# A change to a kernel

A Trainium2 kernel in Tile. Each change is traced through the code before it is run; then its result is given, and at the end why.

## The inputs

From the reference program:

~~~python
D_MODEL = 1024
BATCH = 1
SEQ = 512
DEPTH = 2
N_EVEN = (DEPTH + 1) // 2
N_ODD = DEPTH // 2
EPS = 1e-6
GLA_HEADS = 4
GLA_DK = 64
GLA_DV = 128
GLA_RANK = 16
GLA_TAU = 16.0
GLA_CHUNK = 64
GLA_QK = GLA_HEADS * GLA_DK
GLA_V = GLA_HEADS * GLA_DV
SWA_HEADS = 8
SWA_KV_HEADS = 2
SWA_HEAD_DIM = 64
SWA_GROUP = SWA_HEADS // SWA_KV_HEADS
WINDOW = 128
SWA_BLOCK = 128
SWA_Q = SWA_HEADS * SWA_HEAD_DIM
SWA_KV = SWA_KV_HEADS * SWA_HEAD_DIM
N_BUCKETS = 32
MAX_DISTANCE = 128
IN_SPLITS = (GLA_QK, GLA_QK, GLA_V, GLA_V, GLA_RANK, SWA_Q, SWA_KV, SWA_KV)
IN_COLS = GLA_QK + GLA_QK + GLA_V + GLA_V + GLA_RANK + SWA_Q + SWA_KV + SWA_KV
MIX_OUT = GLA_V + SWA_Q
POOL_WINDOWS = (2, 4, 8, 16)
POOL_GROUP = D_MODEL // 4
D_FF = 4 * D_MODEL
kernel_name = "hybrid_gla_swa_pool_adaln"
_drawn_inputs = setup_inputs
def setup_inputs(seed: int = 0) -> dict:
    key = jax.random.key(seed)
    ks = jax.random.split(key, 17)
    f32 = jnp.float32
    nrm = lambda k, s: jax.random.normal(k, s, f32)
    return {
        "x": nrm(ks[0], (BATCH, SEQ, D_MODEL)),
        "c": nrm(ks[1], (BATCH, D_MODEL)),
        "norm_w": 1.0 + 0.05 * nrm(ks[2], (DEPTH, 2, D_MODEL)),
        "ada_w": nrm(ks[3], (DEPTH, 2, D_MODEL, 3 * D_MODEL)) * (0.5 * D_MODEL ** -0.5),
        "ada_b": 0.01 * nrm(ks[4], (DEPTH, 2, 3 * D_MODEL)),
        "attn_w_in": nrm(ks[5], (N_EVEN, D_MODEL, IN_COLS)) * D_MODEL ** -0.5,
        "gla_w_gate": nrm(ks[6], (N_EVEN, GLA_RANK, GLA_QK)) * GLA_RANK ** -0.5,
        "gla_b_gate": 0.1 * nrm(ks[7], (N_EVEN, GLA_QK)),
        "gla_norm_w": 1.0 + 0.05 * nrm(ks[8], (N_EVEN, GLA_DV)),
        "attn_sinks": 0.5 * nrm(ks[9], (N_EVEN, SWA_HEADS)),
        "attn_w_out": nrm(ks[10], (N_EVEN, MIX_OUT, D_MODEL)) * MIX_OUT ** -0.5,
        "rel_bias": 0.5 * nrm(ks[11], (N_BUCKETS, SWA_HEADS)),
        "pool_w": nrm(ks[12], (N_ODD, 4, POOL_GROUP, POOL_GROUP)) * POOL_GROUP ** -0.5,
        "pool_scale": 1.0 + 0.1 * nrm(ks[13], (N_ODD, D_MODEL)),
        "mlp_w1": nrm(ks[14], (DEPTH, D_MODEL, D_FF)) * D_MODEL ** -0.5,
        "mlp_w2": nrm(ks[15], (DEPTH, D_FF, D_MODEL)) * D_FF ** -0.5,
        "final_norm_w": 1.0 + 0.05 * nrm(ks[16], (D_MODEL,)),
    }
def setup_inputs(seed=0):
    import zlib
    import numpy as np
    out = dict(_drawn_inputs(seed))
    spreads = {}
    factors = {'gla_b_gate': 7.136,
     'gla_norm_w': 7.063,
     'attn_sinks': 8.0,
     'rel_bias': 2.931,
     'pool_scale': 3.237}
    for name, (base, spread) in spreads.items():
        noise = np.random.default_rng([zlib.crc32(name.encode()), seed]).standard_normal(out[name].shape)
        drawn = base * np.exp(spread * noise) if base else spread * noise
        out[name] = __import__('jax').numpy.asarray(drawn.astype(out[name].dtype))
    for name, factor in factors.items():
        out[name] = (out[name] * factor).astype(out[name].dtype)
    return out
~~~

## The kernel

This version passes the check below. Parts that the changes do not touch are left out, as marked.

~~~python
import math
from contextlib import ExitStack
import numpy as np
import concourse.bass as bass
import concourse.tile as tile
from concourse import mybir
from concourse.masks import make_identity
from concourse._compat import with_exitstack
F32 = mybir.dt.float32
F32R = mybir.dt.float32r
I32 = mybir.dt.int32
AF = mybir.ActivationFunctionType
ALU = mybir.AluOpType
AX = mybir.AxisListType
P = 128
T = 512
D = 1024
ND = D // P
NT = T // P
FF = 4096
FC = 512
NFC = FF // FC
EPS = 1e-6
LR = 384
RAW = 1024
HALF = T // 2
# ... lines 27 to 43 left out
def _bands():
    bands = np.zeros((P, 4, HALF), np.float32)
# ... lines 46 to 54 left out
class _InOrder:
    def __init__(self, tc, engine):
        self.tc, self.engine = tc, engine
# ... lines 58 to 61 left out
def trunk(ctx: ExitStack, tc: tile.TileContext, ins, out):
    nc = tc.nc
    V, S, G, TE = nc.vector, nc.scalar, nc.gpsimd, nc.tensor
    PSUM = bass.MemoryType.PSUM
    const = ctx.enter_context(tc.tile_pool(name="const", bufs=1))
    xpool = ctx.enter_context(tc.tile_pool(name="xpool", bufs=1))
    h_a = ctx.enter_context(tc.tile_pool(name="h_a", bufs=1))
    wraw = ctx.enter_context(tc.tile_pool(name="wraw", bufs=4))
    wsplit = ctx.enter_context(tc.tile_pool(name="wsplit", bufs=4))
# ... lines 71 to 73 left out
    ps_tp = ctx.enter_context(tc.tile_pool(name="ps_tp", bufs=1, space=PSUM))
# ... lines 75 to 77 left out
    def nm(s):
        uid[0] += 1
        return f"{s}_{uid[0]}"
    def mm_ps():
        return ps_mm.tile([P, 512], F32, tag="mm", name=nm("mm"))
    def sc_ps():
        return ps_sc.tile([P, 512], F32, tag="sc", name=nm("sc"))
    def tp_ps():
        return ps_tp.tile([P, 512], F32, tag="tp", name=nm("tp"))
    def po_ps():
        return ps_po.tile([P, 512], F32, tag="po", name=nm("po"))
    def ad_ps():
        return ps_ad.tile([P, 512], F32, tag="ad", name=nm("ad"))
    def wk(tag, shape, dt=F32, bufs=None):
        kw = {} if bufs is None else {"bufs": bufs}
        return work.tile(list(shape), dt, tag=tag, name=nm(tag), **kw)
    HALVES = (slice(0, HALF), slice(HALF, T))
    Q = _InOrder(tc, nc.sync)
    c_sb = const.tile([P, ND], F32, name="c_sb")
    Q.dma_start(c_sb, ins["c"][0].rearrange("(p k) -> p k", p=P))
    first = ExitStack()
    fpool = first.enter_context(tc.tile_pool(name="first", bufs=1))
    big = lambda name: fpool.tile([P, D], F32, tag="big", name=nm(name), bufs=14)
    wv00 = ins["ada_w"][0, 0].rearrange("(p k) n -> p k n", p=P)
    def ada_loads(j0, nj):
        w = nj * P
        kt_ = 1024 // (2 * w)
        tiles = []
        for k0 in range(0, ND, kt_):
            rv = big("adaw").rearrange("p (s k n) -> p s k n", s=2, k=kt_)
            for s in range(2):
                c0 = 1024 * s + j0 * P
                Q.dma_start(rv[:, s], wv00[:, k0 : k0 + kt_, c0 : c0 + w])
            tiles.append(rv)
        return tiles
    ada_first = ada_loads(0, 1)
    xin = [big("xin") for tb in range(NT)]
    for tb in range(NT):
        Q.dma_start(xin[tb], ins["x"][0, P * tb : P * tb + P, :])
    ident = const.tile([P, P], F32, name="ident")
    make_identity(nc, ident)
    rows = wk("acc", (P, T))
    rows_b, rows_v = rows[:, 0:P], rows[0:11, P : 2 * P]
    nc.scalar.dma_start(rows_b[0:96], ins["ada_b"].rearrange("l s (j p) -> (l s j) p", p=P))
    nc.scalar.dma_start(rows_b[96:P], ins["norm_w"].rearrange("l s (j p) -> (l s j) p", p=P))
    G.dma_start(rows_v[0:8], ins["pool_scale"].rearrange("l (j p) -> (l j) p", p=P))
    G.dma_start(rows_v[8:9], ins["gla_norm_w"])
    G.dma_start(rows_v[9:11], ins["gla_b_gate"].rearrange("l (j p) -> (l j) p", p=P))
    inv_d = const.tile([P, P], F32, name="inv_d")
    G.memset(inv_d, 1.0 / D)
    inv_v = const.tile([P, P], F32, name="inv_v")
    G.memset(inv_v, 1.0 / P)
    one_col = const.tile([P, 63], F32, name="one_col")
    G.memset(one_col, 0.0)
    G.memset(one_col[:, 31:32], 1.0)
    eps = const.tile([P, 1], F32, name="eps")
    G.memset(eps, EPS)
    S.preload_act_table_set("natural_log_exp_and_others")
    sc = const.tile([P, ND], F32, name="sc")
    ec = const.tile([P, ND], F32, name="ec")
    S.activation(ec, c_sb, AF.Exp, scale=-1.0)
    V.tensor_scalar(ec, ec, 1.0, None, op0=ALU.add)
    V.reciprocal(ec, ec)
    V.tensor_tensor(sc, c_sb, ec, op=ALU.mult)
    cols_b = const.tile([P, 96], F32, name="cols_b")
    cols_n = const.tile([P, 32], F32, name="cols_n")
    tp = tp_ps()[:, 0:P]
    TE.transpose(tp, rows_b, ident)
    S.copy(cols_b, tp[:, 0:96])
    V.tensor_scalar(cols_n, tp[:, 96:P], -0.5, None, op0=ALU.mult)
    cols_v = const.tile([P, 11], F32, name="cols_v")
    tp = po_ps()
    TE.transpose(tp[:, 0:11], rows_v, ident[0:11, 0:11])
    S.copy(cols_v, tp[:, 0:11])
    V.tensor_scalar(cols_v[:, 8:9], cols_v[:, 8:9], -0.5, None, op0=ALU.mult)
    gnw = cols_v[:, 8:9]
    bgate = lambda j: cols_v[:, 9 + j : 10 + j]
    x = [xpool.tile([P, T], F32, name=f"x{j}") for j in range(ND)]
    sqsum = {}
    def add_square(j, hf, n_, fast=False):
        new, xj = (lambda: wk("acc", (P, T))[:, 0:HALF]) if fast else (lambda: wk("sq", (P, HALF))), x[j][:, HALVES[hf]]
        if n_ == 0:
            sqsum[hf] = [wk("sqsum", (P, HALF))]
        elif n_ == 1 and fast:
            sqsum[hf].append(pp.tile([P, HALF], F32, tag="sqsum2", name=nm("sqsum2")))
        i = n_ % len(sqsum[hf])
        if n_ < len(sqsum[hf]) and (n_ == 0 or fast):
            S.activation(sqsum[hf][i], xj, AF.Square)
        else:
            sq = new()
            S.activation(sq, xj, AF.Square)
            e = V if i == 1 or n_ == ND - 1 else G
            e.tensor_tensor(sqsum[hf][i], sqsum[hf][i], sq, op=ALU.add)
        if n_ == ND - 1 and fast:
            V.tensor_tensor(sqsum[hf][0], sqsum[hf][0], sqsum[hf][1], op=ALU.add)
    def rsqrt2(ms, y0, u):
        S.activation(y0, ms, AF.Ln, bias=eps)
        S.activation(y0, y0, AF.Exp, scale=-0.5)
        S.activation(u, y0, AF.Square)
# ... lines 177 to 186 stand in the diff
            mods[l, s] = (const.tile([P, 24], F32, name=f"mod{l}{s}"), const.tile([P, ND], F32, name=f"amul{l}{s}"))
    ada_rows = const.tile([P, P], F32, name="ada_rows")
    G.memset(ada_rows, 0.0)
    def ada_sum(accs, m_view, b_view, n):
        ada_bias(ada_cross(accs, n), m_view, b_view)
    def ada_bias(ps, m_view, b_view):
        if len(m_view.shape) == 3:
            ps = ps.rearrange("p (s j) -> p s j", s=2)
        V.tensor_tensor(m_view, ps, b_view, op=ALU.add)
    def ada_cross(accs, n):
        ps = ad_ps()[:, 0:n]
        for j in range(n):
            for i, acc in enumerate(accs):
                TE.matmul(ps[:, j : j + 1], acc(j), one_col[:, 31:32], start=i == 0, stop=i == len(accs) - 1)
        return ps
    def ada_acc(acc, rv, sk, first):
        if first:
            V.tensor_scalar(acc, rv, sk, None, op0=ALU.mult)
        else:
            V.scalar_tensor_tensor(acc, rv, sk, acc, op0=ALU.mult, op1=ALU.add)
    def ada_cols(l, s, c0, share=1):
        mod, am = mods[l, s]
        acc = wk("acc", (P, T))
        wv = ins["ada_w"][l, s].rearrange("(p k) n -> p k n", p=P)
        for k0 in range(0, ND, 2):
            rt = wraw.tile([P, RAW], F32, tag="raw", name=nm("adaw"))
            rv = rt.rearrange("p (k n) -> p k n", k=2)
            nc.sync.dma_start(rv, wv[:, k0 : k0 + 2, c0 : c0 + 512])
            if k0 < ND - 2 * share:
                for k in range(2):
                    ada_acc(acc, rv[:, k], sc[:, k0 + k : k0 + k + 1], k0 + k == 0)
            else:
                for k in range(2):
                    S.mul(rv[:, k], rv[:, k], sc[:, k0 + k : k0 + k + 1])
                G.tensor_tensor(rv[:, 0], rv[:, 0], rv[:, 1], op=ALU.add)
                G.tensor_tensor(acc, acc, rv[:, 0], op=ALU.add)
        n_, o = c0 // 512, 8 * (2 * l + s)
        r = o + n_
        ps = ad_ps()[:, 0:P]
        for j in range(4):
            TE.matmul(ps[32 * j : 32 * j + 32], one_col[:, 31 - r : 63 - r], acc[:, j * P : (j + 1) * P],
                      start=True, stop=True)
        V.tensor_tensor(ada_rows, ada_rows, ps, op=ALU.add)
        if n_ == 5 or n_ == 3 and l == 0:
            n0 = 4 if l == 0 and n_ == 5 else 0
            ps = ad_ps()[:, 0 : 4 * (n_ + 1 - n0)]
            TE.matmul(ps, ada_rows, ident.rearrange("p (j c) -> p c j", c=32)[:, o + n0 : r + 1], start=True, stop=True)
            b0 = (l * 2 + s) * 24
            V.tensor_tensor(mod[:, 4 * n0 : 4 * n_ + 4], ps, cols_b[:, b0 + 4 * n0 : b0 + 4 * n_ + 4], op=ALU.add)
            if n0 == 0:
                b0 = (l * 2 + s) * 8
                V.scalar_tensor_tensor(am, mod[:, 8:16], 1.0, cols_n[:, b0 : b0 + 8], op0=ALU.add, op1=ALU.mult)
# ... lines 239 to 252 stand in the diff
        n = a * b
        rt = wraw.tile([P, RAW], F32, tag="raw", name=nm("w"))
        if parts == 1:
            nc.sync.dma_start(rt[:, :n].rearrange("p (a b) -> p a b", a=a), src)
        else:
            dst = rt[:, :n].rearrange("p (a c b) -> p a c b", a=a, c=parts)
            for i in range(parts):
                nc.sync.dma_start(dst[:, :, i], src[:, :, i])
        pool = wsplit
        if spare:
            turn[0] += 1
            if turn[0] % 6 >= 4:
                pool = spare[0]
        th = pool.tile([P, RAW], F32R, tag="wh", name=nm("wh"))
        tl = pool.tile([P, RAW], F32R, tag="wl", name=nm("wl"))
        S.copy(th[:, :n], rt[:, :n])
        lo.tensor_tensor(tl[:, :n], rt[:, :n], th[:, :n].bitcast(F32), op=ALU.subtract)
        return (
            th[:, :n].rearrange("p (a b) -> p a b", a=a),
            tl[:, :n].rearrange("p (a b) -> p a b", a=a),
        )
    def mm3(ps, wh, wl, ah, al, start, stop):
        TE.matmul(ps, wh, ah, start=start, stop=False)
        TE.matmul(ps, wh, al, start=False, stop=False)
        TE.matmul(ps, wl, ah, start=False, stop=stop)
    def x_update(j, ps, g, ts=slice(0, T)):
        V.scalar_tensor_tensor(x[j][:, ts], ps, g, x[j][:, ts], op0=ALU.mult, op1=ALU.add)
    def down_halves(tiles, ah, al, g, ks, between, squares=True):
        for hf, ts in enumerate(HALVES):
            for j in range(ND):
                ps = mm_ps()[:, 0:HALF]
                cs = slice(j % 2 * P, (j % 2 + 1) * P)
                wh, wl = tiles[j // 2]
                for i in range(ks):
                    mm3(ps, wh[:, i, cs], wl[:, i, cs], ah(i)[:, ts], al(i)[:, ts], i == 0, i == ks - 1)
                x_update(j, ps, g[:, j : j + 1], ts)
                if squares:
                    add_square(j, hf, j)
                else:
                    between(hf, j)
            if squares:
                between(hf)
    w_in = ins["attn_w_in"][0].rearrange("(k p) n -> p k n", p=P)
    late = ExitStack()
    mod00, am00 = mods[0, 0]
    hh, hl = new_h(h_a)
    V, S, G, TE = [_InOrder(tc, e) for e in (V, S, G, TE)]
    def w_loads(j0, nj):
        tiles = []
        for j in range(j0, j0 + nj):
            rt = big("w")
            Q.dma_start(rt[:, 0:768], w_in[:, j, 1552:2320])
            tiles.append(rt)
        return tiles
    def w_hi(raws):
        his = []
        for rt in raws:
            th = wsplit.tile([P, RAW], F32R, tag="wh", name=nm("wh"))
            S.copy(th[:, 0:768], rt[:, 0:768])
            his.append(th)
        return his
    def w_lo(raws, his):
        los = []
        for rt, th in zip(raws, his):
            tl = wsplit.tile([P, RAW], F32R, tag="wl", name=nm("wl"))
            G.tensor_tensor(tl[:, 0:768], rt[:, 0:768], th[:, 0:768].bitcast(F32), op=ALU.subtract)
            los.append(tl)
        return los
    def ada_on_dve(rvs, ks, acc, first):
        kt_ = ND // len(rvs)
        for k in ks:
            ada_acc(acc, rvs[k // kt_][:, :, k % kt_], sc[:, k : k + 1], first and k == ks[0])
    def ada_on_act(rvs, acc):
        for k in range(2):
            S.mul(rvs[0][:, :, k], rvs[0][:, :, k], sc[:, k : k + 1])
        G.tensor_tensor(acc, rvs[0][:, :, 0], rvs[0][:, :, 1], op=ALU.add)
    def ada_psum(nj, acc):
        return ada_cross([lambda j: acc[:, j // nj, j % nj * P : (j % nj + 1) * P]], 2 * nj)
    def ada_mod(j0, nj, ps):
        some = lambda t: t.rearrange("p (s j) -> p s j", s=2)[:, :, j0 : j0 + nj]
        ada_bias(ps, some(mod00[:, 0:16]), some(cols_b[:, 0:16]))
        js = slice(j0, j0 + nj)
        V.scalar_tensor_tensor(am00[:, js], mod00[:, 8 + j0 : 8 + j0 + nj], 1.0, cols_n[:, js],
                               op0=ALU.add, op1=ALU.mult)
    new_acc = lambda nj: wk("acc", (P, T))[:, : 2 * nj * P].rearrange("p (s n) -> p s n", s=2)
    acc = new_acc(1)
    ada_on_dve(ada_first, range(ND), acc, True)
# ... lines 340 to 342 left out
    rs00 = sc_ps()
    tps = [f() for f in (sc_ps, tp_ps, po_ps, mm_ps, mm_ps, mm_ps)]
    def x_in(tb, js):
        for j in js:
            TE.transpose(tps[j][:, tb * P : (tb + 1) * P], xin[tb][:, j * P : (j + 1) * P], ident)
    def rs_bcast(tb):
        TE.matmul(rs00[:, tb * P : (tb + 1) * P], ss[:, tb : tb + 1].broadcast_to([P, P]), ident, start=True, stop=True)
    def x_copy(j, e):
        e(x[j], tps[j])
    def rms_of(t0, t1, between=None):
        s_, y_ = ss[:, t0:t1], sy[:, t0:t1]
        V.tensor_scalar(s_, s_, 1.0 / D, EPS, op0=ALU.mult, op1=ALU.add)
        S.activation(y_, s_, AF.Ln)
        S.activation(y_, y_, AF.Exp, scale=-0.5)
        if between:
            between()
        V.tensor_tensor(s_, s_, y_, op=ALU.mult)
        V.tensor_tensor(s_, s_, y_, op=ALU.mult)
        V.scalar_tensor_tensor(s_, s_, 3.0, y_, op0=ALU.subtract, op1=ALU.mult)
    for tb in range(NT):
# ... lines 363 to 365 left out
        S.activation(sqx, xin[tb], AF.Square, accum_out=ss[:, tb : tb + 1])
# ... lines 367 to 369 left out
    for tb in range(NT):
# ... lines 371 to 375 left out
    def x_scaled(j):
        xr[j] = fpool.tile([P, T], F32, tag="xr", name=nm("xr"), bufs=4)
        V.tensor_tensor(xr[j], x[j], rs00, op=ALU.mult)
    def h_parts(j):
        S.activation(hh[j], xr[j], AF.Identity, bias=mod00[:, j : j + 1], scale=am00[:, j : j + 1])
        S.activation(xr[j], xr[j], AF.Identity, bias=mod00[:, j : j + 1], scale=am00[:, j : j + 1])
    def h_lo(j):
        G.tensor_tensor(hl[j], xr[j], hh[j].bitcast(F32), op=ALU.subtract)
# ... lines 384 to 391 left out
    def qkv(i, k_):
        j0, nj = stages[i]
        his, los = parts[i]
        for j in range(j0, j0 + nj):
            w, a = ((his, hh), (los, hh), (his, hl))[k_]
            for c in range(6):
                TE.matmul(qkv_ps[c], w[j - j0][:, c * P : (c + 1) * P], a[j], start=j == 0 and k_ == 0,
                          stop=j == ND - 1 and k_ == 2)
# ... lines 400 to 409 left out
        for tb in range(NT):
# ... lines 411 to 414 left out
    for i, (j0, nj) in enumerate(stages):
        js = range(j0, j0 + nj)
# ... lines 417 to 452 left out
    V, S, G, TE = nc.vector, nc.scalar, nc.gpsimd, nc.tensor
    first.close()
    with ExitStack() as st:
        gp_ = st.enter_context(tc.tile_pool(name="gla", bufs=1))
        gw = st.enter_context(tc.tile_pool(name="gla_w", bufs=2))
        swa_stack = ExitStack()
        sp = swa_stack.enter_context(tc.tile_pool(name="swa", bufs=1, side="right"))
# ... lines 460 to 475 left out
        G.affine_select(out=caus, in_=caus, compare_op=ALU.is_ge, fill=0.0, base=0,
                        pattern=[[0, 2], [1, P]], channel_multiplier=-1)
# ... lines 478 to 484 left out
        bias = [sp.tile([P, 4, 256], F32, name=f"bias{i}") for i in range(2)]
# ... lines 486 to 509 left out
        tp = tp_ps()
        for tb in range(NT):
# ... lines 512 to 515 left out
        def swa(n, kv):
            lo = 0 if n else 128
# ... lines 518 to 557 left out
        def proj(tiles, c0, m=P):
            ps = mm_ps()
            for k in range(ND):
                wh, wl, kk = tiles[k]
                mm3(ps[0:m], wh[:, kk, c0 : c0 + m], wl[:, kk, c0 : c0 + m], hh[k], hl[k], k == 0, k == ND - 1)
            return ps
        def load_cols(c0, n, per):
            by = []
            for k0 in range(0, ND, per):
                wh, wl = load_w(w_in[:, k0 : k0 + per, c0 : c0 + n], per, n, lo=G)
                by += [(wh, wl, i) for i in range(per)]
            return by
        def load_w_pair(i):
            by = []
            for k0 in (0, 4):
                src = w_in[:, k0 : k0 + 4, 0:512].rearrange("p k (b n) -> p k b n", b=2)
                wh, wl = load_w(src[:, :, :, i * P : (i + 1) * P], 4, 256, 2, lo=G)
# ... lines 575 to 583 left out
        def gates():
# ... lines 585 to 588 left out
            for i in range(2):
# ... lines 590 to 598 left out
                for c in range(8):
                    cs = slice(64 * c, 64 * c + 64)
# ... lines 601 to 613 left out
        def k_end(i):
            e = gw.tile([P, T], F32, tag="ga", name=nm("ke"))
            V.tensor_tensor(e.rearrange("p (n c) -> p n c", c=64), kt[i].rearrange("p (n c) -> p n c", c=64),
                            dec[i].unsqueeze(2).broadcast_to([P, 8, 64]), op=ALU.mult)
            tp = mm_ps()
            for tb in range(NT):
                TE.transpose(tp[:, tb * P : (tb + 1) * P], e[:, tb * P : (tb + 1) * P], ident)
            S.copy(kn[:, :, i * P : (i + 1) * P], tp.rearrange("p (a b) -> p a b", a=NT))
        def v_block(half, tbs):
            if tbs[0] == 0:
                wt["v"] = load_cols(512 + 256 * half, 256, 4)
            ps2 = mm_ps()
            for n_, tb in enumerate(tbs):
                ps = ps2[:, 256 * n_ : 256 * n_ + 256]
                for k in range(ND):
                    wh, wl, kk = wt["v"][k]
                    ah, al = hh[k][:, tb * P : (tb + 1) * P], hl[k][:, tb * P : (tb + 1) * P]
                    TE.matmul(ps, ah, wh[:, kk], start=k == 0, stop=False)
                    TE.matmul(ps, ah, wl[:, kk], start=False, stop=False)
                    TE.matmul(ps, al, wh[:, kk], start=False, stop=k == ND - 1)
# ... lines 634 to 659 left out
        h_b = ctx.enter_context(tc.tile_pool(name="h_b", bufs=1, side="right"))
# ... lines 661 to 667 left out
        oh, ol = new_h(h_a)
        carry = [None]
        def gla_intra(tb):
            ts_ = slice(tb * P, (tb + 1) * P)
            aT = lw.tile([P, 4, P], F32, tag="aT", name=nm("aT"))
            G.memset(aT, 0.0)
            for o in range(2):
                ps = sc_ps().rearrange("p (h i) -> p h i", h=4)
                for i in range(2):
                    TE.matmul(ps[:, i], kt[i][rows2[o], ts_], qt[i][rows2[o], ts_], start=True, stop=True)
                V.copy_predicated(aT[:, 2 * o : 2 * o + 2], caus.bitcast(I32), ps[:, 0:2])
            return aT
        def gla_state(tb):
            state = carry[0]
            states = [state]
            for cc in range(2):
# ... lines 684 to 687 left out
                pd = tp_ps()
                for h in range(4):
                    TE.matmul(pd[rows2[h % 2], (h // 2) * P : (h // 2 + 1) * P],
                                     kn[tk, tb, h * 64 : h * 64 + 64], gv[tb][tk, h * P : (h + 1) * P],
                                     start=True, stop=True)
                new = gw.tile([P, 256], F32, tag="state", name=nm("state"), bufs=4)
                if state is None:
                    V.tensor_copy(new, pd[:, 0:256])
                else:
                    for i in range(2):
                        V.scalar_tensor_tensor(new[:, i * P : (i + 1) * P], state[:, i * P : (i + 1) * P],
                                               dec[i][:, c : c + 1], pd[:, i * P : (i + 1) * P],
                                               op0=ALU.mult, op1=ALU.add)
                state = new
                states.append(state)
            carry[0] = state
            return [(cc, states[cc]) for cc in range(2) if states[cc] is not None]
        def gla_out(tb, aT, inter):
            ts_ = slice(tb * P, (tb + 1) * P)
            on = lw.tile([P, T], F32, tag="on", name=nm("on"))
            sq = gw.tile([P, T], F32, tag="ga", name=nm("osq"))
            for o in range(2):
                po = po_ps()[:, 0:256]
                for i in range(2):
                    h = 2 * i + o
                    TE.matmul(po[:, i * P : (i + 1) * P], gv[tb][:, h * P : (h + 1) * P], aT[:, 2 * o + i],
                                     start=True, stop=not inter)
                    for n_, (cc, s_) in enumerate(inter):
                        TE.matmul(po[:, i * P + 64 * cc : i * P + 64 * cc + 64],
                                         s_[rows2[o], i * P : (i + 1) * P],
                                         qt[i][rows2[o], tb * P + 64 * cc : tb * P + 64 * cc + 64],
                                         start=False, stop=n_ == len(inter) - 1)
                cs = slice(256 * o, 256 * o + 256)
                S.activation(sq[:, cs], po, AF.Square)
                S.mul(on[:, cs], po, gnw)
            pm = sc_ps()
            TE.matmul(pm, inv_v, sq, start=True, stop=True)
            rs = rsqrt2(pm, gw.tile([P, T], F32, tag="gm", name=nm("gy")), gw.tile([P, T], F32, tag="ga", name=nm("gu")))
            V.tensor_tensor(on, on, rs, op=ALU.mult)
            on4 = on.rearrange("p (h t) -> p h t", h=4)
            V.tensor_tensor(on4, on4, gg[:, :, ts_], op=ALU.mult)
            for o in range(2):
                for i in range(2):
                    h, cs = 2 * i + o, slice((2 * o + i) * P, (2 * o + i + 1) * P)
                    S.copy(oh[h][:, ts_], on[:, cs])
                    V.tensor_tensor(ol[h][:, ts_], on[:, cs], oh[h][:, ts_].bitcast(F32), op=ALU.subtract)
        w_out = ins["attn_w_out"][0].rearrange("(k p) n -> p k n", p=P)
        def swa_out(jp):
            wh, wl = load_w(w_out[:, 4:8, jp * 256 : jp * 256 + 256], 4, 256, lo=G)
            for j in (2 * jp, 2 * jp + 1):
                ps = mm_ps()
                cs = slice(j % 2 * P, (j % 2 + 1) * P)
                for i in range(4):
                    mm3(ps, wh[:, i, cs], wl[:, i, cs], oh[4 + i], ol[4 + i], i == 0, i == 3)
                x_update(j, ps, mod00[:, 16 + j : 17 + j])
# ... lines 743 to 746 left out
        for i in range(4):
            S.copy(oh[4 + i], osw[i])
            G.tensor_tensor(ol[4 + i], osw[i], oh[4 + i].bitcast(F32), op=ALU.subtract)
        for tb in range(NT):
            nxt = (gla_intra(tb + 1), gla_state(tb + 1)) if tb + 1 < NT else None
            with tc.issue_after(log_exp.ins):
                gla_out(tb, aT, inter)
            if nxt:
                aT, inter = nxt
            swa_out(tb)
            ada_cols(0, 1, 1024 + 512 * tb)
        tiles = [load_w(w_out[:, 0:4, jp * 256 : jp * 256 + 256], 4, 256) for jp in range(4)]
        h = new_h(h_b)
        def h_half(hf):
            rs = rstd(hf)
            for j in range(ND):
                make_h(0, 1, h, j, HALVES[hf], rs)
        down_halves(tiles, lambda i: oh[i], lambda i: ol[i], mod00[:, 16:24], 4, h_half)
# ... lines 765 to 864 stand in the diff
        if c <= 6:
            ada_cols(1, 0, 512 * (c - 1))
            ada_cols(1, 1, 512 * (c - 1))
    pool_stack = ExitStack()
    pp = pool_stack.enter_context(tc.tile_pool(name="poolm", bufs=1))
    gs = const.tile([P, ND], F32, name="gs")
    mod10, am10 = mods[1, 0]
    band_h = pp.tile([P, 4, HALF], F32R, name="band_h")
    first_h = pp.tile([P, 4, PAD], F32R, name="first_h")
    first_l = pp.tile([P, 4, PAD], F32R, name="first_l")
# ... lines 875 to 882 stand in the diff
        rt = wraw.tile([P, RAW], F32, tag="raw", name=nm("band"))
        rv = rt.rearrange("p (g n) -> p g n", g=4)
        nc.sync.dma_start(rv, ins["bands"])
        S.copy(band_h, rv)
        rt = wraw.tile([P, RAW], F32, tag="raw", name=nm("band"))
        rv = rt[:, 0 : 4 * PAD].rearrange("p (g n) -> p g n", g=4)
        nc.sync.dma_start(rv, ins["band_starts"])
        S.copy(first_h, rv)
        V.tensor_tensor(first_l, rv, first_h.bitcast(F32), op=ALU.subtract)
        V.tensor_tensor(gs, mod10[:, 16:24], cols_v[:, 0:8], op=ALU.mult)
        S.copy(shift_h, mod10[:, 0:8])
        V.tensor_tensor(shift_l, mod10[:, 0:8], shift_h.bitcast(F32), op=ALU.subtract)
        pw = ins["pool_w"][0].rearrange("g (k p) n -> p (g k) n", p=P)
        for g in range(4):
            if g % 2 == 0:
                rt = wraw.tile([P, RAW], F32, tag="raw", name=nm("pw"))
                nc.sync.dma_start(rt.rearrange("p (a b) -> p a b", a=4), pw[:, 2 * g : 2 * g + 4])
                ps = sc_ps()
            rv = rt[:, g % 2 * T : (g % 2 + 1) * T]
            wh, wl = h_tile(4 + g, True, "pwh"), h_tile(4 + g, False, "pwl")
            S.copy(wh, rv)
            V.tensor_tensor(wl, rv, wh.bitcast(F32), op=ALU.subtract)
            o = ps[:, g % 2 * 256 : (g % 2 + 1) * 256]
            for k in range(2):
                j = 2 * g + k
                pw_h[j], pw_l[j] = [t_[:, 256 * k : 256 * k + 256] for t_ in (wh, wl)]
                for i, (sh, w) in enumerate(((shift_h, pw_h), (shift_h, pw_l), (shift_l, pw_h))):
# ... lines 910 to 946 stand in the diff
        if hf:
            for u in (u_h, u_l):
                mms.append((ps[:, 0:PAD], u[b0 - 1, g][:, cs], band_h[:, g, P : P + PAD]))
        else:
            for u, r in ((u_h, first_h), (u_h, first_l), (u_l, first_h)):
                mms.append((ps[:, 0:PAD], u[0, g][:, cs], r[:, g]))
        for u in (u_h, u_l):
# ... lines 954 to 978 stand in the diff
    ss = fp.tile([P, 24], F32, name="ss", bufs=1)
    outs = {}
    def finish(hf, j):
        for tb in (2 * hf, 2 * hf + 1):
            if j % 4 == 0:
                outs[tb, j // 4] = sc_ps() if j < 4 else (tp_ps if tb % 2 else po_ps)()
            TE.transpose(outs[tb, j // 4][:, j % 4 * P : (j % 4 + 1) * P], x[j][:, tb * P : (tb + 1) * P], ident)
            if j in (3, 6, 7):
                c, c0, c1 = {3: (0, 0, 512), 6: (1, 0, 384), 7: (2, 384, 512)}[j]
                S.activation(wk("acc", (P, T))[:, c0:c1], outs[tb, j // 4][:, c0:c1], AF.Square,
                             accum_out=ss[:, 4 * tb + c : 4 * tb + c + 1])
            if j == ND - 1:
                r, y = ss[:, 16 + tb : 17 + tb], ss[:, 20 + tb : 21 + tb]
                V.reduce_sum(r, ss[:, 4 * tb : 4 * tb + 3], axis=AX.X)
                V.tensor_scalar(r, r, 1.0 / D, EPS, op0=ALU.mult, op1=ALU.add)
                S.activation(y, r, AF.Ln)
                S.activation(y, y, AF.Exp, scale=-0.5)
                V.scalar_tensor_tensor(r, r, y, y, op0=ALU.mult, op1=ALU.mult)
                V.tensor_scalar(r, r, -0.5, 1.5, op0=ALU.mult, op1=ALU.add)
                V.tensor_tensor(r, r, y, op=ALU.mult)
                o = wraw.tile([P, RAW], F32, tag="raw", name=nm("o"))
                for q in range(2):
# ... lines 1001 to 1007 stand in the diff
    import concourse.bacc as bacc
    from concourse.bass_utils import run_bass_kernel_spmd
    nc = bacc.Bacc("TRN2", target_bir_lowering=False, num_devices=1)
    given = {name: np.ascontiguousarray(inputs[name]) for name in _INS}
    given["bucket_rows"] = _bucket_rows()
    given["bands"], given["band_starts"] = _bands()
    arrays, aps = {}, {}
    for name, a in given.items():
        arrays[f"in_{name}"] = a
        aps[name] = nc.dram_tensor(f"in_{name}", a.shape, mybir.dt.from_np(a.dtype), kind="ExternalInput").ap()
# ... lines 1018 to 1022 left out
~~~

## The check

Each version is built for the chip and then run in the instruction-level simulator with its race detector on. The run must end, and the outputs must be finite and agree with the reference within bounds. A version can fail by a data race, a semaphore race, a deadlock, NaN or inf, wrong values, a read of memory that it has not written, or a refusal by the build. The simulator fills memory that was never written with NaN and refuses most reads of bytes that still belong to an earlier tile. Tile gives a tile its slot at its first write; tiles of one tag take their slots in the order in which the code first writes them, while other ready work may be reordered; a deadlock over slots is found when the kernel is built.

## Change 1, to the kernel above

~~~diff
--- before.py
+++ after.py
@@ -177,10 +177,14 @@
         V.scalar_tensor_tensor(u, ms, EPS, u, op0=ALU.add, op1=ALU.mult)
         V.scalar_tensor_tensor(u, u, 3.0, y0, op0=ALU.subtract, op1=ALU.mult)
         return u
-    def rstd(hf):
-        ps = ad_ps()[:, 0:HALF]
-        TE.matmul(ps, inv_d, sqsum[hf][0], start=True, stop=True)
-        return rsqrt2(ps, wk("rs_y", (P, HALF)), wk("rs_u", (P, HALF)))
+    def rstd(hf, cols=HALF):
+        ps = ad_ps()[:, 0:cols]
+        if cols == HALF:
+            TE.matmul(ps, inv_d, sqsum[hf][0], start=True, stop=True)
+        else:
+            for b in range(cols):
+                TE.matmul(ps[:, b : b + 1], sqsum[hf][0][:, b * P : (b + 1) * P], inv_d[:, 0:1], start=True, stop=True)
+        return rsqrt2(ps, wk("rs_y", (P, HALF))[:, 0:cols], wk("rs_u", (P, HALF))[:, 0:cols])
     mods = {}
     for l in range(2):
         for s in range(2):
@@ -239,14 +243,19 @@
     def new_h(pool):
         return ([pool.tile([P, T], F32R, tag=f"hh{j}", name=nm("hh")) for j in range(ND)],
                 [pool.tile([P, T], F32R, tag=f"hl{j}", name=nm("hl")) for j in range(ND)])
-    def make_h(l, s, h, j, ts, rs):
+    def make_h(l, s, h, j, ts, rs, mix=False):
         mod, am = mods[l, s]
-        hh, hl = h
         t = wk("ht", (P, HALF))
-        V.scalar_tensor_tensor(t, x[j][:, ts], am[:, j : j + 1], rs, op0=ALU.mult, op1=ALU.mult)
-        S.activation(hh[j][:, ts], t, AF.Identity, bias=mod[:, j : j + 1])
-        V.scalar_tensor_tensor(hl[j][:, ts], t, mod[:, j : j + 1], hh[j][:, ts].bitcast(F32),
-                               op0=ALU.add, op1=ALU.subtract)
+        hj, lj, shift, scale = h[0][j][:, ts], h[1][j][:, ts], mod[:, j : j + 1], am[:, j : j + 1]
+        if mix and j % 2:
+            V.tensor_tensor(t, x[j][:, ts], rs, op=ALU.mult)
+            S.activation(hj, t, AF.Identity, bias=shift, scale=scale)
+            S.activation(t, t, AF.Identity, bias=shift, scale=scale)
+            G.tensor_tensor(lj, t, hj.bitcast(F32), op=ALU.subtract)
+        else:
+            V.scalar_tensor_tensor(t, x[j][:, ts], scale, rs, op0=ALU.mult, op1=ALU.mult)
+            S.activation(hj, t, AF.Identity, bias=shift)
+            V.scalar_tensor_tensor(lj, t, shift, hj.bitcast(F32), op0=ALU.add, op1=ALU.subtract)
     spare = []
     turn = [0]
     def load_w(src, a, b, parts=1, lo=V):
@@ -765,100 +774,74 @@
         late.close()
     gp = ctx.enter_context(tc.tile_pool(name="mlp", bufs=2))
     spare.append(ctx.enter_context(tc.tile_pool(name="wsplit2", bufs=2)))
-    def mlp(l, h, after, filler, squares=True):
-        hh, hl = h
-        gate = mods[l, 1][0][:, 16:24]
-        w1 = ins["mlp_w1"][l].rearrange("(k p) f -> p k f", p=P)
-        w2 = ins["mlp_w2"][l].rearrange("(f p) d -> p f d", p=P)
-        def act(gh, gl, f, ts, ps):
+    class Mlp:
+        def __init__(self, l, h):
+            self.h, self.gate = h, mods[l, 1][0][:, 16:24]
+            self.w1 = ins["mlp_w1"][l].rearrange("(k p) f -> p k f", p=P)
+            self.w2 = ins["mlp_w2"][l].rearrange("(f p) d -> p f d", p=P)
+        def new_g(self):
+            return (gp.tile([P, 4, T], F32R, tag="gh", name=nm("gh")), gp.tile([P, 4, T], F32R, tag="gl", name=nm("gl")))
+        def act(self, g, f, ts, ps):
+            gh, gl = g
             r = gp.tile([P, T], F32, tag="r", name=nm("r"))[:, 0 : ts.stop - ts.start]
             S.activation(r, ps, AF.Relu)
             S.activation(gh[:, f, ts], r, AF.Square)
             V.tensor_tensor(r, r, r, op=ALU.mult)
             V.tensor_tensor(gl[:, f, ts], r, gh[:, f, ts].bitcast(F32), op=ALU.subtract)
-        def new_g():
-            return (gp.tile([P, 4, T], F32R, tag="gh", name=nm("gh")), gp.tile([P, 4, T], F32R, tag="gl", name=nm("gl")))
-        def up_first():
-            gs = [new_g(), new_g()]
-            tiles = {(fp, k0): load_w(w1[:, k0 : k0 + 4, 256 * fp : 256 * fp + 256], 4, 256, lo=V)
-                     for fp in range(3) for k0 in (0, 4)}
-            def mm_up(ps, f, k, ts):
-                wh, wl = tiles[f // 2, k // 4 * 4]
-                cs = slice(f % 2 * P, (f % 2 + 1) * P)
-                mm3(ps, wh[:, k % 4, cs], wl[:, k % 4, cs], hh[k][:, ts], hl[k][:, ts], k == 0, k == ND - 1)
-            for ts in HALVES:
-                new = (tp_ps, po_ps) if l == 0 else (mm_ps, mm_ps)
-                banks = [e() for e in new]
-                view = lambda f: banks[f % 2][:, f // 2 % 2 * HALF : (f // 2 % 2 + 1) * HALF]
+        def load_first(self, lo):
+            self.gs = [self.new_g(), self.new_g()]
+            self.first = {(fp, k0): load_w(self.w1[:, k0 : k0 + 4, 256 * fp : 256 * fp + 256], 4, 256, lo=lo)
+                          for fp in range(3) for k0 in (0, 4)}
+        def up_part(self, ps, f, k, ts):
+            (hh, hl), (wh, wl) = self.h, self.first[f // 2, k // 4 * 4]
+            cs = slice(f % 2 * P, (f % 2 + 1) * P)
+            mm3(ps, wh[:, k % 4, cs], wl[:, k % 4, cs], hh[k][:, ts], hl[k][:, ts], k == 0, k == ND - 1)
+        def up_half(self, hf, wide, banks):
+            ts = HALVES[hf]
+            for fs in [range(wide)] + [[f] for f in range(wide, 6)]:
+                pss = [banks()[:, 0:HALF] for f in fs]
                 for k in range(ND):
-                    for f in range(2):
-                        mm_up(view(f), f, k, ts)
-                for f in range(2):
-                    act(*gs[0], f, ts, view(f))
-                for f in range(2, 6):
-                    if f == 4 or f == 5 and l == 0:
-                        banks[f % 2] = new[f % 2]()
-                    elif f == 5:
-                        view = lambda f: banks[0][:, HALF:T]
-                    for k in range(ND):
-                        mm_up(view(f), f, k, ts)
-                    act(*gs[f // 4], f % 4, ts, view(f))
-            return gs
-        def up(c, g=None):
-            gh, gl = g or new_g()
-            for f in range(2 if g else 0, 4):
+                    for ps, f in zip(pss, fs):
+                        self.up_part(ps, f, k, ts)
+                for ps, f in zip(pss, fs):
+                    self.act(self.gs[f // 4], f % 4, ts, ps)
+        def up(self, c, g=None):
+            hh, hl = self.h
+            f0 = 2 if g else 0
+            g = g or self.new_g()
+            for f in range(f0, 4):
                 if f % 2 == 0:
                     by = []
                     for k0 in (0, 4):
                         c0 = c * FC + f * P
-                        wh, wl = load_w(w1[:, k0 : k0 + 4, c0 : c0 + 256], 4, 256)
+                        wh, wl = load_w(self.w1[:, k0 : k0 + 4, c0 : c0 + 256], 4, 256)
                         by += [(wh, wl, i) for i in range(4)]
                 ps = mm_ps()
                 cs = slice(f % 2 * P, (f % 2 + 1) * P)
                 for k in range(ND):
                     wh, wl, kk = by[k]
                     mm3(ps, wh[:, kk, cs], wl[:, kk, cs], hh[k], hl[k], k == 0, k == ND - 1)
-                act(gh, gl, f, slice(0, T), ps)
-            return gh, gl
-        def down(c, gh, gl):
+                self.act(g, f, slice(0, T), ps)
+            return g
+        def down(self, c, g):
+            gh, gl = g
             for j in range(ND):
                 if j % 2 == 0:
-                    wh, wl = load_w(w2[:, 4 * c : 4 * c + 4, j * P : j * P + 256], 4, 256)
+                    wh, wl = load_w(self.w2[:, 4 * c : 4 * c + 4, j * P : j * P + 256], 4, 256)
                 ps = mm_ps()
                 cs = slice(j % 2 * P, (j % 2 + 1) * P)
                 for f in range(4):
                     mm3(ps, wh[:, f, cs], wl[:, f, cs], gh[:, f], gl[:, f], f == 0, f == 3)
-                x_update(j, ps, gate[:, j : j + 1])
-        def down_last(gs):
-            tiles = {}
-            for hf, js in enumerate((range(ND), (2, 3, 4, 5, 6, 7, 0, 1))):
-                ts = HALVES[hf]
-                for n_, j in enumerate(js):
-                    if hf == 0 or j < 2:
-                        tiles[j] = load_w(w2[:, 24:32, j * P : (j + 1) * P], 8, P, lo=G)
-                    wh, wl = tiles[j]
-                    ps = mm_ps()[:, 0:HALF]
-                    for f in range(8):
-                        gh, gl = gs[f // 4]
-                        mm3(ps, wh[:, f], wl[:, f], gh[:, f % 4, ts], gl[:, f % 4, ts], f == 0, f == 7)
-                    x_update(j, ps, gate[:, j : j + 1], ts)
-                    add_square(j, hf, n_)
-                    after[0](hf, j)
-                after[1](hf)
-        prev, g1 = up_first()
-        for c in range(1, NFC):
-            g = up(c, g1 if c == 1 else None)
-            if c < NFC - 1 or not squares:
-                down(c - 1, *prev)
-            filler(c)
-            gs, prev = (prev, g), g
-        if squares:
-            down_last(gs)
-            return
-        c = NFC - 1
-        tiles = [load_w(w2[:, 4 * c : 4 * c + 4, jp * 256 : jp * 256 + 256], 4, 256) for jp in range(4)]
-        gh, gl = prev
-        down_halves(tiles, lambda i: gh[:, i], lambda i: gl[:, i], gate, 4, after, squares)
+                x_update(j, ps, self.gate[:, j : j + 1])
+        def middle(self, last, filler):
+            gs = self.gs
+            for c in range(1, NFC):
+                g = self.up(c, gs[1] if c == 1 else None)
+                if c > 1:
+                    gs.append(g)
+                if c - 1 < last:
+                    self.down(c - 1, gs[c - 1])
+                filler(c)
     def filler0(c):
         if c == 7:
             pool_load()
@@ -875,8 +858,11 @@
     shift_w = pp.tile([P, 4, 256], F32, name="shift_w")
     shift_h = pp.tile([P, ND], F32R, name="shift_h")
     shift_l = pp.tile([P, ND], F32R, name="shift_l")
-    pw_h, pw_l, u_h, u_l, u_ps, h1 = {}, {}, {}, {}, {}, []
-    bank4 = lambda g: (sc_ps, sc_ps, tp_ps, po_ps)[g]()
+    pw_h, pw_l, u_h, u_l, u_parts, u_ps = {}, {}, {}, {}, {}, {}
+    four = [0]
+    def bank4():
+        four[0] += 1
+        return (sc_ps, sc_ps, tp_ps, po_ps)[(four[0] - 1) % 4]()
     def h_tile(i, hi, name):
         return h_a.tile([P, T], F32R, tag=f"{'hh' if hi else 'hl'}{i}", name=nm(name))
     def pool_load():
@@ -910,37 +896,35 @@
                     TE.matmul(o, sh[:, j : j + 1].broadcast_to([P, P]), w[j], start=k + i == 0, stop=k + i == 3)
             if g % 2:
                 S.copy(shift_w[:, g - 1 : g + 1].rearrange("p g n -> p (g n)"), ps)
-    def pool_in(hf, j):
-        if not h1:
-            h1.append(new_h(h_b))
-        ts, g, am = HALVES[hf], j // 2, am10[:, j : j + 1]
-        part = lambda lo, j_: h1[0][lo][j_][:, HALVES[1]]
-        S.mul(part(0, j), x[j][:, ts], am)
-        V.scalar_tensor_tensor(part(1, j), x[j][:, ts], am, part(0, j).bitcast(F32), op0=ALU.mult, op1=ALU.subtract)
-        if j % 2 == 0:
-            return
-        ps = u_ps[hf, g] = bank4(g if hf == 0 else (g - 1) % 4)
+    part = lambda lo, j: h1[lo][j][:, HALVES[1]]
+    def pool_a(hf, j):
+        V.scalar_tensor_tensor(part(1, j), x[j][:, HALVES[hf]], am10[:, j : j + 1], part(0, j).bitcast(F32),
+                               op0=ALU.mult, op1=ALU.subtract)
+    def pool_in(hf, g):
+        ps = u_ps[hf, g] = bank4()
         for b in range(2):
             tb, o = slice(b * P, (b + 1) * P), ps[:, 256 * b : 256 * b + 256]
-            for j_ in (j - 1, j):
-                a_h, a_l = part(0, j_)[:, tb], part(1, j_)[:, tb]
-                TE.matmul(o, a_h, pw_h[j_], start=j_ < j, stop=False)
-                TE.matmul(o, a_h, pw_l[j_], start=False, stop=False)
-                TE.matmul(o, a_l, pw_h[j_], start=False, stop=j_ == j)
-    def pool_scale_u(hf, g, rs):
-        ps = u_ps[hf, g]
+            for j in (2 * g, 2 * g + 1):
+                a_h, a_l = part(0, j)[:, tb], part(1, j)[:, tb]
+                TE.matmul(o, a_h, pw_h[j], start=j % 2 == 0, stop=False)
+                TE.matmul(o, a_h, pw_l[j], start=False, stop=False)
+                TE.matmul(o, a_l, pw_h[j], start=False, stop=j % 2 == 1)
+    def pool_scale_u(hf, g):
+        ps, rs = u_ps[hf, g], rs_u[hf]
         th, tl = h_tile(4 * hf + g, True, "uh"), h_tile(4 * hf + g, False, "ul")
         for b in range(2):
             o = ps[:, 256 * b : 256 * b + 256]
             V.scalar_tensor_tensor(o, o, rs[:, b : b + 1], shift_w[:, g], op0=ALU.mult, op1=ALU.add)
+            u_h[2 * hf + b, g], u_l[2 * hf + b, g] = [t_[:, 256 * b : 256 * b + 256] for t_ in (th, tl)]
         S.copy(th, ps)
-        V.tensor_tensor(tl, ps, th.bitcast(F32), op=ALU.subtract)
-        for b in range(2):
-            u_h[2 * hf + b, g], u_l[2 * hf + b, g] = [t_[:, 256 * b : 256 * b + 256] for t_ in (th, tl)]
-    def pool_out(hf, n, ps):
+        u_parts[hf, g] = th, tl
+    def pool_lo_u(hf, g):
+        th, tl = u_parts[hf, g]
+        V.tensor_tensor(tl, u_ps[hf, g], th.bitcast(F32), op=ALU.subtract)
+    def pool_out(hf, n):
         g, b0 = n // 2, 2 * hf
         cs = slice(n % 2 * P, (n % 2 + 1) * P)
-        ps = ps[:, n % 2 * HALF : (n % 2 + 1) * HALF]
+        ps = out_ps[hf, n] = bank4()[:, 0:HALF]
         mms = []
         for u in (u_h, u_l):
             mms.append((ps, u[b0, g][:, cs], band_h[:, g]))
@@ -954,25 +938,71 @@
             mms.append((ps[:, P:HALF], u[b0 + 1, g][:, cs], band_h[:, g, 0:P]))
         for i, (o, lhs, rhs) in enumerate(mms):
             TE.matmul(o, lhs, rhs, start=i == 0, stop=i == len(mms) - 1)
-        x_update(n, ps, gs[:, n : n + 1], HALVES[hf])
-    def pool_mix(hf):
-        gr = (0, 1, 2, 3) if hf == 0 else (1, 2, 3, 0)
-        ps = ad_ps()[:, 0:2]
-        for b in range(2):
-            TE.matmul(ps[:, b : b + 1], sqsum[hf][0][:, b * P : (b + 1) * P], inv_d[:, 0:1], start=True, stop=True)
-        rs = rsqrt2(ps, wk("rs_y", (P, HALF))[:, 0:2], wk("rs_u", (P, HALF))[:, 0:2])
-        for g in gr:
-            pool_scale_u(hf, g, rs)
-        for i, g in enumerate(gr):
-            ps = bank4(i)
-            for n in (2 * g, 2 * g + 1):
-                pool_out(hf, n, ps)
-                add_square(n, hf, 2 * i + n % 2, True)
-        rs = rstd(hf)
-        for j in range(ND):
-            make_h(1, 1, h1[0], j, HALVES[hf], rs)
-    mlp(0, h, (pool_in, pool_mix), filler0)
+    mlp0 = Mlp(0, h)
+    mlp0.load_first(V)
+    alternate = [0]
+    def tp_po():
+        alternate[0] += 1
+        return (po_ps, tp_ps)[alternate[0] % 2]()
+    for hf in range(2):
+        mlp0.up_half(hf, 2, tp_po)
+    mlp0.middle(6, filler0)
+    h1 = new_h(h_b)
+    mlp1 = Mlp(1, h1)
+    out_ps, rs_u, rs_h, down_ps, up_ps, counts = {}, {}, {}, {}, {}, {}
+    tiles, again = [[load_w(mlp0.w2[:, 24:32, j * P : (j + 1) * P], 8, P, lo=G) for j in js] for js in (range(ND), range(2))]
+    mlp1.load_first(G)
+    def nth(*key):
+        counts[key] = counts.get(key, -1) + 1
+        return counts[key]
+    def s_down(hf, j, part):
+        ts, (wh, wl) = HALVES[hf], (again if hf and j < 2 else tiles)[j]
+        if part != "b":
+            down_ps[hf, j] = mm_ps()[:, 0:HALF]
+        for f in {"": range(8), "a": range(4), "b": range(4, 8)}[part]:
+            gh, gl = mlp0.gs[6 + f // 4]
+            mm3(down_ps[hf, j], wh[:, f], wl[:, f], gh[:, f % 4, ts], gl[:, f % 4, ts], f == 0, f == 7)
+    def s_x(hf, j, _):
+        x_update(j, down_ps[hf, j], mlp0.gate[:, j : j + 1], HALVES[hf])
+        add_square(j, hf, nth("x", hf))
+        S.mul(part(0, j), x[j][:, HALVES[hf]], am10[:, j : j + 1])
+    def s_y(hf, n, _):
+        x_update(n, out_ps[hf, n], gs[:, n : n + 1], HALVES[hf])
+        add_square(n, hf, nth("y", hf), True)
+    def s_r(hf, *_):
+        rs_u[hf] = rstd(hf, 2)
+    def s_R(hf, *_):
+        rs_h[hf] = rstd(hf)
+    def s_f(hf, f, part):
+        if part != "b":
+            up_ps[hf, f] = mm_ps()[:, 0:HALF]
+        for k in {"": range(8), "a": range(4), "b": range(4, 8)}[part]:
+            mlp1.up_part(up_ps[hf, f], f, k, HALVES[hf])
+    steps = {
+        "d": s_down, "x": s_x, "y": s_y, "r": s_r, "R": s_R, "f": s_f,
+        "a": lambda hf, j, _: pool_a(hf, j),
+        "u": lambda hf, g, _: pool_in(hf, g),
+        "s": lambda hf, g, _: pool_scale_u(hf, g),
+        "t": lambda hf, g, _: pool_lo_u(hf, g),
+        "b": lambda hf, n, _: pool_out(hf, n),
+        "h": lambda hf, j, _: make_h(1, 1, h1, j, HALVES[hf], rs_h[hf], True),
+        "g": lambda hf, f, _: mlp1.act(mlp1.gs[f // 4], f % 4, HALVES[hf], up_ps[hf, f]),
+    }
+    E = mybir.EngineType
+    with tc.manual_schedule(engines={E.PE, E.DVE, E.Activation}):
+        for step in ("dA0 xA0 aA0 dA1 xA1 aA1 dA2 xA2 aA2 uA0 dA3 xA3 aA3 dA4 xA4 aA4 uA1 dA5 xA5 aA5 dA6 xA6 aA6 uA2 "
+            "dA7 xA7 aA7 dB2 rA uA3 "
+            "sA0 sA1 tA0 dB3 xB2 sA2 tA1 bA0 sA3 tA2 yA0 aB2 dB4a tA3 "
+            "bA2 bA1 xB3 yA2 yA1 dB4b aB3 bA4 bA3 yA4 yA3 dB5a xB4 bA6 bA5 yA6 yA5 aB4 dB5b bA7 yA7 uB1 "
+            "xB5 dB6 RA aB5 dB7 xB6 aB6 hA0 hA1 hA2 uB2 dB0 xB7 aB7 hA3 hA4 hA5 uB3 dB1 xB0 aB0 hA6 hA7 "
+            "xB1 aB1 fA0 rB uB0 fA1 gA0 "
+            "sB1 sB2 tB1 bB2 sB3 tB2 yB2 fA2a gA1 "
+            "bB4 bB3 sB0 yB4 yB3 tB3 fA2b tB0 bB6 bB5 yB6 yB5 fA3a gA2 bB0 bB7 yB0 yB7 fA3b bB1 yB1 "
+            "fA4 gA3 RB fA5 gA4 hB0 hB1 hB2 hB3 gA5 hB4 hB5 hB6 hB7 "
+        ).split():
+            steps[step[0]]("AB".index(step[1]), int(step[2:3] or 0), step[3:])
     pool_stack.close()
+    mlp1.up_half(1, 3, mm_ps)
     fp = ctx.enter_context(tc.tile_pool(name="fin", bufs=2))
     fwb = fp.tile([P, D], F32, name="fwb", bufs=1)
     nc.sync.dma_start(fwb, ins["final_norm_w"].partition_broadcast(P))
@@ -1001,7 +1031,10 @@
                     qs = slice(q * T, (q + 1) * T)
                     V.scalar_tensor_tensor(o[:, qs], outs[tb, q], r, fwb[:, qs], op0=ALU.mult, op1=ALU.mult)
                     nc.sync.dma_start(out[0, tb * P : (tb + 1) * P, qs], o[:, qs])
-    mlp(1, h1[0], finish, lambda c: None, squares=False)
+    mlp1.middle(7, lambda c: None)
+    tiles = [load_w(mlp1.w2[:, 28:32, jp * 256 : jp * 256 + 256], 4, 256) for jp in range(4)]
+    gh, gl = mlp1.gs[7]
+    down_halves(tiles, lambda i: gh[:, i], lambda i: gl[:, i], mlp1.gate, 4, finish, False)
 _INS = ["x", "c", "norm_w", "ada_w", "ada_b", "attn_w_in", "gla_w_gate", "gla_b_gate", "gla_norm_w",
         "attn_sinks", "attn_w_out", "rel_bias", "pool_w", "pool_scale", "mlp_w1", "mlp_w2", "final_norm_w"]
 def kernel(**inputs):
~~~

### Trace

1. The diff in order.
 - `rstd`: gains `cols`. With 2 columns it makes two one-column matmuls into the `ad` bank.
 - `make_h`: gains a `mix` branch for odd j (V, S, S, G on tile `ht`).
 - `Mlp` class: replaces `mlp`. `load_first`, `up_half`, `up`, `down` and `middle` use tags `gh`, `gl`, `r`, `raw`, `wh`, `wl`, `mm`, and mlp0's `up_half` takes its banks from `tp` and `po`.
 - `bank4`: now counts its own calls through `(sc_ps, sc_ps, tp_ps, po_ps)`.
 - `pool_a`, `pool_in`, `pool_scale_u`, `pool_lo_u`, `pool_out`: the former pool code, split; `pool_out` now takes a bank per n.
 - Step table: a string of steps run under `tc.manual_schedule` for PE, DVE and Activation.
 - Tail: `mlp1.up_half(1, 3, mm_ps)`, `middle(7, ...)`, `down_halves`.

2. `rstd(hf, 2)`: each matmul takes `sqsum[hf][0][:, b*P:(b+1)*P]` as [128,128] and `inv_d[:, 0:1]`, giving the token sums in column b. This is what `pool_mix` wrote before. `rsqrt2` works on [P,2] slices with bias `eps`. The values agree.

3. `make_h` with mix: t = x·rs, then hj = scale·t + shift in F32R. The second activation rewrites t in place as scale·t + shift, and G forms t − hj. G reads only SBUF (`t`, `hj`), so its ban on PSUM is not touched. This equals the even branch in value. Closed.

4. Does the `Mlp` indexing hold? `gs` starts as two tiles. At c=1, `up(1, gs[1])` fills f 2..3 of chunk 1, because `load_first` covers six f blocks (4 of chunk 0, 2 of chunk 1). At c=2..7 `gs.append(g)` gives indexes 2..7. For mlp0, `last=6` runs down for c−1 = 0..5, so chunks 6 and 7 remain, read by `mlp0.gs[6 + f // 4]`. For mlp1, `last=7` runs 0..6 and `gs[7]` goes to `down_halves`. With gp `bufs=2`, mlp1's `new_g` pair is first written at `gA0`, after every d step has issued (`dB1` is the last). Closed.

5. Which PSUM slots exist? `ps_tp` has `bufs=1` on a printed line. The other pool lines are left out. The earlier line `tps = [f() for f in (sc_ps, tp_ps, po_ps, mm_ps, mm_ps, mm_ps)]` beside `rs00 = sc_ps()` shows sc two deep and mm three deep, and with tp, po and ad this makes the 8 banks of PSUM.

6. Mm slots: `dA0 xA0 dA1 xA1 ...` frees one slot per pair. In the middle, `dB4a` follows `xB2`, then `xB3` precedes `dB4b`; three live at most. `fA0 fA1 gA0`, then `fA2a gA1 fA2b`, `fA3a gA2`: at most three. `fA4 gA3 fA5 gA4 gA5` likewise. Closed.

7. Bank4 calls, numbered in code order, with bank (n−1)%4.
 - Half A: uA0=1 sc, uA1=2 sc, uA2=3 tp, uA3=4 po; bA0=5 sc, bA2=6 sc, bA1=7 tp, bA4=8 po, bA3=9 sc, bA6=10 sc, bA5=11 tp, bA7=12 po.
 - Half B: uB1=13 sc, uB2=14 sc, uB3=15 tp, uB0=16 po; bB2=17 sc, bB4=18 sc, bB3=19 tp, bB6=20 po, then bB5, bB0, bB7, bB1.

8. Half A: does every reuse come after the last reader? A u tile's last reader is `pool_lo_u`, whose line is `V.tensor_tensor(tl, u_ps[hf, g], th.bitcast(F32), op=ALU.subtract)`.
 - bA0 takes uA0's slot: tA0 stands before it.
 - bA2 takes uA1's: tA1 stands before.
 - bA1 takes tp from uA2: tA2 stands in `sA3 tA2 yA0`, before.
 - bA4 takes po from uA3: tA3 stands directly before `bA2 bA1`.
 - bA3, bA6, bA5, bA7 take the slots of bA0, bA2, bA1, bA4: yA0, yA2, yA1, yA4 each stand before. In half A the order is sound.

9. Start of half B: uB1 takes bA3's slot (yA3 before), uB2 bA6's (yA6), uB3 tp from bA5 (yA5), uB0 po from bA7 (yA7). Closed.

10. Output of half B: the string reads `sB1 sB2 tB1 bB2 sB3 tB2 yB2 fA2a gA1 bB4 bB3 sB0 yB4 yB3 tB3 fA2b tB0 bB6`.
 - bB2 takes uB1's slot: tB1 stands before it.
 - bB4 takes uB2's: tB2 before.
 - bB3 takes tp, the single slot, from uB3. uB3's last reader is tB3, and that stands after bB3. Question: can tB3 still run first?

11. tB3 is a DVE instruction reading `u_ps[1, 3]` and `th` of `sB3`; neither depends on bB3, so with free ordering it could be pulled ahead. But the whole string is inside `tc.manual_schedule(engines={E.PE, E.DVE, E.Activation})`, naming the DVE as an engine whose order is the written one. In that order DVE carries `sB0`, `yB4`, `yB3`, `tB3`. `s_y` for n=3 is `x_update(3, out_ps[1, 3], ...)`, a V instruction that reads the tile bB3 writes. So yB3 waits for the bB3 matmuls; these wait for the release of the tp slot; the release waits for tB3; tB3 stands behind yB3 on DVE. That is a closed cycle.

12. Might the slot chain be looser? `tp_ps` always uses the one tag `tp` with `bufs=1`, so there is no second slot. Might bB3 be another bank? Half A consumes 12 calls (4 u, 8 b), a multiple of 4, so half B starts again at sc and its third u and third b both land on tp. `pool_load` calls `sc_ps` directly and does not advance `four`. The count stands.

13. Remaining places, briefly. bB6 takes po from uB0 after tB0. The u tiles of half B use tags hh4..hh7, where pw tiles live; sB1 to sB3 come after uB0, the last pw reader. `part` tiles are read by u steps before h steps of half B write the same columns: hB0 comes after uB0. No fault found in these.

14. Weighing: arithmetic and indexing hold. The slot cycle of steps 10 and 11 does not depend on timing: it lies in the fixed order of the string, and a deadlock over slots is met while the kernel is built, before any run could show a value or a race. The one reserve is that `manual_schedule` is not described by any printed line; if it let DVE reorder, the cycle would open. The forecast is a deadlock found by the build at bB3, tB3 and yB3.

Verdict before the run: it deadlocks (chance of passing: 7 in 100).

### Result

The version deadlocked.

~~~text
DeadlockException: Deadlock detected!
Tile wh_1088_6731 (needed by I-6733, InstTensorCopy from kernel.py::277) is waiting for a slot of tag 'wh' of pool 'wsplit' (bufs=4); all of that tag's slots are held by wh_930_5387, wh_933_5393, wh_936_5399, wh_945_5417.
Tile w_1107_6869 (needed by I-6870, InstDMACopy from kernel.py::265) is waiting for a slot of tag 'raw' of pool 'wraw' (bufs=4); all of that tag's slots are held by w_1087_6729, w_1090_6735, w_1097_6801, w_1102_6835.
Tile wh_1103_6837 (needed by I-6839, InstTensorCopy from kernel.py::277) is waiting for a slot of tag 'wh' of pool 'wsplit2' (bufs=2); all of that tag's slots are held by wh_939_5405, wh_942_5411.
Tile tp_1042_6312 (needed by I-6313, InstMatmult from kernel.py::940) is waiting for a slot of tag 'tp' of pool 'ps_tp' (bufs=1); all of that tag's slots are held by tp_1018_6123.
If the tiles on a line above must be live at the same time, raise bufs= for their tag or give some of them another tag.
  line 1052, in kernel: with tile.TileContext(nc, schedule_with_timeline_sim=True) as tc:
~~~

## Trying a fix

Steps 10 and 11 found it: tp_1042 is bB3's bank, tp_1018 is uB3's, and tB3 stands behind yB3. The wh and raw lines are followers, as wh_930 to wh_945 are mlp1's first weights. The repair must put tB3 before bB3.

~~~diff
--- before.py
+++ after.py
@@ -998,5 +998,5 @@
             "xB1 aB1 fA0 rB uB0 fA1 gA0 "
             "sB1 sB2 tB1 bB2 sB3 tB2 yB2 fA2a gA1 "
-            "bB4 bB3 sB0 yB4 yB3 tB3 fA2b tB0 bB6 bB5 yB6 yB5 fA3a gA2 bB0 bB7 yB0 yB7 fA3b bB1 yB1 "
+            "tB3 bB4 bB3 sB0 yB4 yB3 fA2b tB0 bB6 bB5 yB6 yB5 fA3a gA2 bB0 bB7 yB0 yB7 fA3b bB1 yB1 "
             "fA4 gA3 RB fA5 gA4 hB0 hB1 hB2 hB3 gA5 hB4 hB5 hB6 hB7 "
         ).split():
~~~

tB3 then waits only for uB3 and the copy of sB3, both earlier, so the tp slot comes free before bB3. Recounted, bB5, bB0, bB7 and bB1 follow yB2, yB4, yB3 and yB6, the readers of their banks, and bB6 follows tB0. No tile or space is added, and the arithmetic stays. The reserve is a fault after bB3 that the deadlock hid, in the tail or in left-out buffer counts. Chance of passing: 89 in 100.

The patched version passed the check.

The pass confirms that the moved `tB3` opens the cycle and that nothing behind it fails the check; the patched version was not run on a chip. The patch cures the fault and keeps the change, giving up only that `sB0` and `yB4` precede `tB3` on DVE. "waits only for" is too narrow: `gA1` also precedes it there. "must put tB3 before bB3" is too strict: the two run on different engines, so by the rule below tB3 need only stand before yB3 on DVE, and that only while bB3 keeps the tp bank. No second place shows.

## Why change 1 failed

The rule is that a tile gets its slot at its first write and, when all slots of its tag are held, must wait there for the last reader of an old tile; that reader cannot stand, on an engine of fixed order, behind an instruction that needs the new tile. Here the tag has `bufs=1`, so the one old tile is uB3's. Slot waiting is stated by the message; the fixed order is borne out by the runs, as no printed line describes `tc.manual_schedule`. Before the change `pool_mix` wrote every `pool_scale_u`, its low part included, ahead of the first `pool_out`.

On a chip. The build stops while the instructions are being ordered, so no program exists and nothing reaches a chip.

The trace in hindsight. The forecast was right. Steps 10 and 11 decided it, resting on the count in steps 7 and 12. The recount of the bank calls, of the half A reuses in step 8 and of the `Mlp` indexes in step 4 agrees with the code. The result settles the doubt of step 14: the order inside `tc.manual_schedule` did not let tB3 overtake yB3, and the patched version, which moves only tB3, passed. Step 5 inferred the depths of sc and mm from simultaneous allocations because their pool lines are left out; the deciding `tp` depth is printed. The trace did not follow the `wh` slots, which the message also lists, but these are held only because the order stalled.

To carry over. When a change fixes engine order by hand, number the tiles of each tag and, for each reuse of a slot, whatever the tag's `bufs`, check that the old tile's last reader does not stand on its engine behind an instruction that needs the new tile, directly or through other instructions.
